# A change to a kernel

A Trainium2 kernel in raw Bass. Each change is traced through the code before it is run; then its result is given, and at the end why.

## The inputs

From the reference program:

~~~python
D_MODEL = 1024
BATCH = 1
SEQ = 256
DEPTH = 2
N_EVEN = (DEPTH + 1) // 2
N_ODD = DEPTH // 2
MLSTM_HEADS = 4
MLSTM_HEAD_DIM = 128
MLSTM_W = MLSTM_HEADS * MLSTM_HEAD_DIM
MLSTM_CHUNK = 128
CONV_K = 4
NSA_HEADS = 8
NSA_GROUPS = 2
NSA_HPG = NSA_HEADS // NSA_GROUPS
NSA_HEAD_DIM = 64
NSA_W = NSA_HEADS * NSA_HEAD_DIM
NSA_KV_W = NSA_GROUPS * NSA_HEAD_DIM
CMP_LEN = 32
CMP_STRIDE = 16
CMP_HIDDEN = 128
SEL_BLOCK = 64
SEL_TOPK = 16
WINDOW = 512
Q_BLOCK = 128
ROPE_THETA = 500000.0
ROPE_DIM = NSA_HEAD_DIM // 4
EVEN_MIX_W = MLSTM_W + NSA_W
MLSTM_SPLITS = (MLSTM_W,) * 5 + (MLSTM_HEADS, MLSTM_HEADS)
NSA_SPLITS = (NSA_W,) + (NSA_KV_W,) * 6 + (3 * NSA_HEADS, NSA_W)
MLSTM_COLS = sum(MLSTM_SPLITS)
NSA_COLS = sum(NSA_SPLITS)
EVEN_IN_COLS = MLSTM_COLS + NSA_COLS
HGRN_HEADS = 8
HGRN_HEAD_DIM = 128
HGRN_W = HGRN_HEADS * HGRN_HEAD_DIM
HGRN_CHUNK = 64
ODD_IN_COLS = 4 * HGRN_W
EPS = 1e-6
NEG = -1e30
DEPTH_2 = 1
N_META = 16
BLOCK = 128
HEAD_DIM = 64
D_FF = 2816
def setup_inputs(seed=0):
    out = dict(first_inputs(seed))
    for name, value in second_inputs(seed + 1).items():
        if name != "x":
            out[name + "_2"] = value
    return out
def setup_inputs(seed=0):
    import zlib
    import numpy as np
    out = dict(_drawn_inputs(seed))
    spreads = {}
    factors = {'mlstm_conv_b': 8.0,
     'mlstm_head_norm': 8.0,
     'nsa_q_norm': 8.0,
     'nsa_k_norm': 8.0,
     'cmp_k_pos': 8.0,
     'cmp_v_pos': 3.322,
     'hgrn_head_norm': 4.989,
     'ffn1_norm_2': 7.26,
     'mix_norm_2': 4.452,
     'rwkv_w_up_2': 4.806,
     'rwkv_k_k_2': 200.0,
     'rwkv_k_a_2': 3.846,
     'rwkv_lnx_w_2': 195.586,
     'rwkv_lnx_b_2': 194.794,
     'ffn2_norm_2': 27.916,
     'final_norm_2': 22.902}
    for name, (base, spread) in spreads.items():
        noise = np.random.default_rng([zlib.crc32(name.encode()), seed]).standard_normal(out[name].shape)
        drawn = base * np.exp(spread * noise) if base else spread * noise
        out[name] = __import__('jax').numpy.asarray(drawn.astype(out[name].dtype))
    for name, factor in factors.items():
        out[name] = (out[name] * factor).astype(out[name].dtype)
    return out
~~~

## The kernel

This version passes the check below. Parts that the changes do not touch are left out, as marked.

~~~python
from contextlib import ExitStack
import numpy as np
import concourse.bass as bass
from concourse import mybir
F32 = mybir.dt.float32
F32R = mybir.dt.float32r
BF16 = mybir.dt.bfloat16
U32 = mybir.dt.uint32
ALU = mybir.AluOpType
ACT = mybir.ActivationFunctionType
AX = mybir.AxisListType
P = 128
D = 1024
KT = D // P
T = 256
# ... lines 16 to 39 left out
U_EO = U_E + E_UNITS + C_UNITS
U_H = U_EO + KT
U_HO = U_H + H_UNITS
# ... lines 43 to 56 left out
H_F, H_Q, H_Z0, H_IV, H_Z1 = 0, 8, 16, 17, 25
# ... lines 58 to 70 left out
G_EO = G_E + E_UNITS
G_H = G_EO + KT
G_HO = G_H + H_UNITS
G_F1 = G_HO + KT
G_P = G_F1 + GU_UNITS + KT
# ... lines 76 to 79 left out
MM_BANKS = 4
# ... lines 81 to 93 left out
VEC, NVEC = _offsets([
    ("norm0", 8), ("norm1", 8), ("ffn1", 8), ("mix", 8), ("ffn2", 8), ("final", 8),
    ("ev_b", 35), ("conv_w", 32), ("conv_b", 8), ("mnorm", 4), ("nqk", 6), ("kcn", 1),
    ("fp_b", 8), ("qp_b", 8), ("z_b", 8), ("lb0", 8), ("lb1", 8), ("hnorm", 8),
# ... lines 98 to 167 left out
def pack(i):
# ... lines 169 to 257 left out
    col("qp_b", ob[2 * D:3 * D])
# ... lines 259 to 346 left out
def used_by(g):
# ... lines 348 to 352 left out
    for g0, u0, n in ((G_H, U_H, H_UNITS), (G_HO, U_HO, KT),
# ... lines 354 to 359 left out
def program(nc, stream, vec_d, row_d, mat_d, cst_d, x_d, out_d):
    with ExitStack() as ctx:
# ... lines 362 to 364 left out
        def S(name):
            for engine, names in ONCE.items():
                if name in names:
                    name = engine + "_once"
            if name not in sems:
                sems[name] = ctx.enter_context(nc.semaphore(name))
            return sems[name]
# ... lines 372 to 395 left out
        before = sb("before", [P, P])
        notyet_bf = sb("notyet_bf", [P, P], BF16)
        rstd = sb("rstd", [P, TT])
        rstd_tok = sb("rstd_tok", [P, 32])
        ps = ctx.enter_context(nc.psum_tensor("ps", [P, 8, 512], F32))
# ... lines 401 to 449 left out
        fQ = sb("fQ", [P, 8, T], at=hg)
        fZ = mixT[:, :, TM:TT]
# ... lines 452 to 461 left out
        fL = sb("fL", [P, FT, TT], F32R, at=ff)
        fth = sb("fth", [P, 4, TT], at=ff)
        fhalf = sb("fhalf", [P, TT], at=ff)
        ff.close()
        mx = ExitStack()
        pr = sb("pr", [P, 14, 1 + TT], at=mx)
        pA = sb("pA", [P, 4, TT], at=mx)
        pK = sb("pK", [P, 4, TT], at=mx)
        pT = sb("pT", [P, 4, TT], at=mx)
        yT = sb("yT", [P, 4, TT], at=mx)
        eL = sb("eL", [P, 4, 5], at=mx)
        state = sb("state", [P, 2, 4, 64], at=mx)
        AR = hT[:].rearrange("p (m w) t -> p m w t", w=2)
        BK = sq[:].rearrange("p (m w) t -> p m w t", w=2)
        att = ExitStack()
        pC = sb("pC", [P, 4, TT], at=att)
        pD = sb("pD", [P, 4, TT], at=att)
        sbq = sb("sbq", [P, 4, TT], at=att)
        sbk = sb("sbk", [P, 4, 3 * P], at=att)
        sbv = sb("sbv", [P, 4, 3 * P], at=att)
        sbvt = sb("sbvt", [P, 3, 512], at=att)
        zl = sb("zl", [P, 2, 432], at=att)
        zp = sb("zp", [P, 2, 432], at=att)
        zA = sb("zA", [P, 2, 432], at=att)
        pS = sb("pS", [P, 4, 1 + TT], at=att)
        att.close()
        rw = ExitStack()
        rA = sb("rA", [P, 17, 192], at=rw)
        rN0 = sb("rN0", [P, 17, 64], at=rw)
        rGI = sb("rGI", [P, 2, 17, 64], at=rw)
        rN = sb("rN", [P, 2, 17, 64], at=rw)
        rX = sb("rX", [P, 17, 64], at=rw)
        rWA = sb("rWA", [P, 17, P], at=rw)
        rUM = rWA
        tokv = sb("tokv", [P, 17, 64], at=rw)
        tokb = rN[:].rearrange("p w q t -> p (w q t)")[:, 0:2048].rearrange("p (w g) -> p w g", w=2)
        phi = sb("phi", [P, 3, 4, 64], at=rw)
        rR = rN0[:].rearrange("p q t -> p (q t)").rearrange("p (j t) -> p j t", j=4)
        rw.close()
        tail = pT[:].rearrange("p a b -> p (a b)")
        tailA = tail[:, 0:128].rearrange("p (w t) -> p w t", w=2)
        tailB = tail[:, 128:256].rearrange("p (w t) -> p w t", w=2)
        tailV = tail[:, 256:320]
        mx.close()
# ... lines 506 to 512 stand in the diff
            return ps[:, 4 + k % 3, 0:n] if tag == "norm0" else hT[:, k, c0:c0 + n]
        def sq_sum(tag, n):
            return ps[:, 6 if tag in LATE else 5, 0:n]
        def acts(tag):
            return (fxH[:], fxL[:]) if tag in ("second", "ffn2") else (aH[:], aL[:])
        def V(name, i=0):
            return vec[:, VEC[name] + i:VEC[name] + i + 1]
        def C(name, n=P, rows=P):
            at = CST[name]
            return cst[0:rows, at:at + n] if at < CST1 else cst1[0:rows, at - CST1:at - CST1 + n]
        def mid(ap, n):
            return ap.unsqueeze(1).broadcast_to([ap.shape[0], n, ap.shape[-1]])
        def end(ap, n):
            return ap.unsqueeze(2).broadcast_to([ap.shape[0], ap.shape[1], n])
        def in_order(eng, own):
            n = {}
            def step(ins, sem=own):
                key = next((e for e, names in ONCE.items() if sem in names), sem)
                n[key] = n.get(key, 0) + 1
                assert key == sem or once(sem)[1] == n[key], sem
                ins.then_inc(S(sem), 1)
                eng.wait_ge(S(sem), n[key])
            return step, n
        block = ctx.enter_context(nc.Block())
        @block.sync
        def _(sp):
            for k in range(0, KT, 2):
                sp.dma_start(xT[:, k:k + 2, :], x_d[:, k:k + 2, :]).then_inc(S(f"x_in{k // 2}"), 16)
            sp.dma_start(vec[:], vec_d).then_inc(S("early_in"), 16)
            sp.dma_start(cst[:, 0:2 * P], cst_d[:, 0:2 * P]).then_inc(S("early_in"), 16)
            for s in range(SLOTS):
                sp.dma_start(ring[:, s, :], stream[s]).then_inc(S(f"w_ready{s}"), 16)
            sp.dma_start(row[:], row_d.broadcast_to([P, NROW])).then_inc(S("consts_in"), 16)
            sp.dma_start(cst[:, 2 * P:], cst_d[:, 2 * P:CST1]).then_inc(S("consts_in"), 16)
            sp.dma_start(cst1[:], cst_d[:, CST1:NCST]).then_inc(S("consts_in"), 16)
            sp.dma_start(mat[:], mat_d).then_inc(S("consts_in"), 16)
            def refilled(r0, r1):
                with sp.Fori(r0, r1) as it:
                    for s in range(SLOTS):
                        sp.wait_ge(S("w_split"), it * SLOTS + (s + 1 - SLOTS))
                        sp.dma_start(ring[:, s, :], stream[it * SLOTS + s]).then_inc(S(f"w_ready{s}"), 16)
            def refilled_one(u):
                sp.wait_ge(S("w_split"), u - SLOTS + 1)
                if u - SLOTS - U_H in V_LOWS:
                    sp.wait_ge(S("w_split_v"), V_LOWS.index(u - SLOTS - U_H) + 1)
                sp.dma_start(ring[:, u % SLOTS, :], stream[u]).then_inc(S(f"w_ready{u % SLOTS}"), 16)
            rounds = N_UNITS // SLOTS
            v0, v1 = (U_H + V_LOWS[0]) // SLOTS + 1, (U_H + V_LOWS[-1]) // SLOTS + 2
# ... lines 561 to 571 left out
        def _(pool):
# ... lines 573 to 630 left out
            lows(even_unit(MASK_AT), U_H + 20)
            pool.wait_ge(S("key_log"), 2)
            for j in range(20, H_UNITS):
                if j in DECAYS_AT and j > 24:
                    decays(DECAYS_AT[j])
                if j in V_LOWS:
                    pool.wait_ge(S("w_split"), U_H + j)
                    pool.sem_inc(S("w_split"), 1)
                else:
                    low((U_H + j) % SLOTS, U_H + j)
# ... lines 641 to 649 left out
        def _(pe):
# ... lines 651 to 656 left out
            def weights(u):
                pe.wait_ge(S("w_split"), u + 1)
                if u - U_H in V_LOWS:
                    pe.wait_ge(S("w_split_v"), V_LOWS.index(u - U_H) + 1)
                return [w[:, u % SLOTS, :].rearrange("p (k n) -> p k n", n=P) for w in (whi, wlo)]
            def bank(g):
                if g >= MM_BANKS:
                    who = OWNER[g - MM_BANKS]
                    pe.wait_ge(S("drained_" + who), drained(who, g - MM_BANKS))
                return g % MM_BANKS
# ... lines 667 to 684 left out
            def token_pair(u, g, ready):
                pe.wait_ge(S("w_split"), u + 2)
                for v in (u, u + 1):
                    if v - U_H in V_LOWS:
                        pe.wait_ge(S("w_split_v"), V_LOWS.index(v - U_H) + 1)
# ... lines 690 to 833 left out
            def mlstm_back(h):
                pe.wait_ge(S("mlstm_st"), h + 1)
                if h == 0:
                    pe.wait_ge(S("att_o"), 8)
                    pe.wait_ge(S("drained_v"), drained("v", G_E + E_V + 3))
# ... lines 839 to 920 left out
            def project_halves():
                for h, half in enumerate(EO_HALVES):
                    for m in range(4):
                        wh, wl = weights(U_EO + 4 * h + m)
                        b = bank(G_EO + m) if h == 0 else (G_EO + m) % MM_BANKS
# ... lines 926 to 933 left out
            def hgrn_in():
                ready = ("norm_h", KT)
                feature_pair(U_H, G_H, TM, ready)
                norm("norm1", T)
                for j in range(2, H_UNITS - 1):
                    if j in H_PAIRS:
                        token_pair(U_H + j, G_H + j, ready)
                    elif j - 1 not in H_PAIRS:
                        feature_tile(U_H + j, G_H + j, TM, ready)
# ... lines 943 to 946 left out
            def diagonal():
                pe.wait_ge(S("lev_qk"), 1)
                for j in range(16):
                    h, tok = j // 2, slice(j % 2 * P, (j % 2 + 1) * P)
                    for q in range(0, P, 32):
                        at, to = slice(tok.start + q, tok.start + q + 32), (j % 8) * 64 + q % 64
                        m = mm(ps[q:q + 32, 4 + j // 8, to:to + 32], fK[:, h, at], fQ[:, h, at])
# ... lines 954 to 984 left out
            def hgrn():
# ... lines 986 to 999 left out
                feature_tile(U_H + H_UNITS - 1, G_H + H_UNITS - 1, TM, ("norm_h", KT))
            def ffn(tag, u0, g0, first, c0):
                d0 = drained("v", g0 - 1)
                xh, xl = acts(tag)
                def gate_up(it, f4):
                    for j in range(2 * f4, 2 * f4 + 2):
                        pe.wait_ge(S("w_split"), it * 8 + (u0 + j + 1))
                        pe.wait_ge(S("drained_v"), it * 8 + (d0 + j - 3))
                        s = (u0 + j) % SLOTS
                        for k in range(KT):
                            at = slice(k * P, (k + 1) * P)
                            m = mm3(ps[:, (g0 + j) % MM_BANKS, 0:TT - c0], whi[:, s, at], wlo[:, s, at], xh[:, k, c0:TT], xl[:, k, c0:TT],
# ... lines 1012 to 1024 left out
                for m in range(KT):
                    b = bank(g0 + GU_UNITS + m)
                    for k in range(FT):
# ... lines 1028 to 1031 left out
                        if m == 0:
                            pe.wait_ge(S("drained_v"), d0 + 2 * k + 2)
# ... lines 1034 to 1037 left out
            def mixed(h, m):
                wh, wl = weights(U_PO + 4 * h + m)
                b = (G_PO + m) % MM_BANKS
# ... lines 1041 to 1118 left out
            def rwkv():
# ... lines 1120 to 1191 left out
                pe.wait_ge(S("drained_v"), drained("v", G_P + P_UNITS - 1))
# ... lines 1193 to 1354 left out
        def _(act):
            step, act_n = in_order(act, "act_step")
            def func(out, in_, f, sem="act_step", **kw):
                step(nc.scalar.activation(out, in_, f, **kw), sem)
            LOG_EXP = "natural_log_exp_and_others"
            EXP_TANH = "exp_and_others"
            def square(tag, k, c0, n):
                if tag in LATE:
                    act.wait_ge(S("resid_x"), LATE.index(tag) * KT + k + 1)
                    func(acts(tag)[0][:, k, TM:TT], late_tile(k), ACT.Identity, "norm_hi", scale=V(tag, k))
# ... lines 1365 to 1367 left out
            def meta_high():
                for k in range(KT):
                    func(acts("ffn1")[0][:, k, 0:TM], xT[:, k, 0:TM], ACT.Identity, "meta_hi", scale=V("ffn1", k))
            def norm(tag, n):
                act.wait_ge(S("norm_ss"), NORMS.index(tag) + 1)
                r = ps[:, 7, 0:n] if tag == "norm0" else rstd[:, 0:n]
                func(r, ps[:, 7, 0:n], ACT.Ln, scale=1.0 / D, bias=eps[:, 0:1])
                func(r, r, ACT.Exp, "norm_rstd", scale=-0.5)
                if tag == "norm1":
                    func(rstd_tok[:], ps[:, 7, 320:352], ACT.Ln, scale=1.0 / D, bias=eps[:, 0:1])
# ... lines 1378 to 1400 left out
            def squares_behind(tag, u0, n_units, g0, c0, n):
# ... lines 1402 to 1404 left out
                for u in range(u0, u0 + n_units):
                    if u < u0 + n_units - 1:
                        ahead(u)
# ... lines 1408 to 1410 left out
                if tag in LATE:
                    ahead(u0 + n_units - 1)
                if tag == "norm1":
                    ahead_of(U_H, 2)
                norm(tag, n)
                if tag not in LATE:
                    ahead(u0 + n_units - 1)
            def ahead(u, it=0):
                if u + SLOTS >= N_UNITS:
                    return
                v = u + SLOTS
                act.wait_ge(S("w_used"), it * 8 + (u + 1))
                high(v, it)
# ... lines 1424 to 1426 left out
            def ahead_of(u0, n):
                for u in range(u0, u0 + n):
                    ahead(u)
            before_norm = {"norm1": ("drained_v", drained("v", G_EO - 1)), "ffn1": ("drained_v", drained("v", G_HO - 1)),
                           "mix": ("drained_v", drained("v", G_F1 + GU_UNITS - 1)), "ffn2": ("drained_v", drained("v", G_PO - 1)),
                           "final": ("drained_v", drained("v", G_F2 + GU_UNITS - 1))}
            def drain(g, out, width=T, bias=None, rows=P):
                act.wait_ge(S("w_used"), used_by(g))
                kw = {"bias": bias} if bias is not None else {}
                func(out, ps[0:rows, g % MM_BANKS, 0:width], ACT.Identity, "drained_a", **kw)
            def even_in():
# ... lines 1438 to 1446 left out
                for j in range(E_UNITS):
                    if E_QK <= j < E_QK + 8:
                        convolved(j)
                    elif E_OWNER[j] == "a":
                        drain(G_E + j, dst[j], bias=V("ev_b", j))
# ... lines 1452 to 1458 left out
                    ahead(even_unit(j))
# ... lines 1460 to 1473 left out
                    if j == 25:
                        act.wait_ge(S("drained_v"), drained("v", G_E + E_QK + 7))
# ... lines 1476 to 1486 left out
            def memory_out():
# ... lines 1488 to 1490 left out
                ahead(U_EO)
                act.wait_ge(*once("mh_ss"))
                r = ps[:, 4:8, 0:T]
                func(r, r, ACT.Ln, scale=1.0 / P, bias=eps[:, 0:1])
                func(r, r, ACT.Exp, "mh_rs", scale=-0.5)
                ahead(U_EO + 1)
# ... lines 1497 to 1499 left out
            def convolved(j):
                g, m = G_E + j, j - E_QK
                now = ps[:, g % MM_BANKS, 0:T]
                act.wait_ge(S("w_used"), used_by(g))
                func(now, now, ACT.Identity, bias=V("ev_b", j))
                func(qk[:, m, :], now, ACT.Identity, "conv_start", scale=V("conv_w", 4 * m + 3), bias=V("conv_b", m))
            def masks():
# ... lines 1507 to 1510 left out
                func(later_bf[:], C("nge"), ACT.Identity, "masks", scale=-BIG, bias=eps[:, 4:5])
            def queries_sq():
                func(rs[:], nqk[:], ACT.Square, "nqk_sq")
            def queries_rs():
                act.wait_ge(*once("nqk_ss"))
                for b in (4, 5, 7):
                    func(ps[:, b, :], ps[:, b, :], ACT.Ln, scale=1.0 / 64, bias=eps[:, 0:1])
                    func(ps[:, b, :], ps[:, b, :], ACT.Exp, "nqk_rs", scale=-0.5)
                    if b == 4:
                        ahead(U_C)
            def hidden():
                ahead_of(U_C + 1, C_UNITS - 1)
                func(hx[:, 1, :], ps[0:2 * NCMP, 6, 0:2 * P], ACT.Square)
                func(hx[:, 1, :], hx[:, 1, :], ACT.Identity, "hx_sq", scale=0.044715, bias=eps[0:2 * NCMP, 2:3])
# ... lines 1525 to 1534 left out
            def kc_rs():
                act.wait_ge(*once("kc_ss"))
                r = ps[:, 6, 256:256 + NCMP]
                func(r, r, ACT.Ln, scale=1.0 / 64, bias=eps[:, 0:1])
                func(r, r, ACT.Exp, "kc_rs", scale=-0.5)
            def forget_log():
# ... lines 1541 to 1543 left out
                func(ps[:, 7, 64:72], gl[:, 1, :], ACT.Ln, "log1p", bias=eps[:, 2:3])
# ... lines 1545 to 1552 left out
                    nc.scalar.dma_start(mE[i][:, :, 0:T], row(0, 2 * i, 2, 0)).then_inc(S("rows_in"), 16)
                    nc.scalar.dma_start(mE[i][:, :, T:T + P], row(0, 2 * i, 2, P)).then_inc(S("rows_in"), 16)
                nc.scalar.dma_start(mem[:], row(1, 0, 4, 0)).then_inc(S("rows_in"), 16)
            def gate_powers(h):
                act.wait_ge(S("rows_masked"), h // 2 + 1)
                e = mE[h // 2][:, h % 2, :]
                func(e[:, 0:T], e[:, 0:T], ACT.Exp, scale=-1.0, bias=gl[:, 5, h:h + 1])
                func(e[:, T:T + P], e[:, T:T + P], ACT.Exp, "mlstm_e", scale=-1.0, bias=gl[:, 5, 4 + h:5 + h])
            def log_table():
                nc.scalar.preload_act_table_set(LOG_EXP)
            def gates():
                nc.scalar.preload_act_table_set(EXP_TANH)
                func(small[:, :, 8:32], small[:, :, 8:32], ACT.Tanh, "gates_th", scale=0.5)
                func(th[:, 0:4, :], nz[:], ACT.Tanh, "nz_th", scale=0.5)
            def mlstm(m):
                if m >= 1:
                    act.wait_ge(S("mlstm_o"), m)
                    if m >= 3:
                        act.wait_ge(S("mlstm_h"), m - 2)
                    func(ps[:, 7, T:2 * T], ps[:, 7, T:2 * T], ACT.Abs, "mlstm_d")
                if m < 2:
                    gate_powers(m + 2)
            def weighted(p, turn):
                t = p - 1 if p <= 4 else 4 + 2 * (p - 5) + turn
                act.wait_ge(S("att_tr"), t + 1)
                if t >= 2:
                    act.wait_ge(S("att_av"), t - 1 if t < 6 else 4 + (t - 4) // 2)
                func(pt[:, t % 2, :], ps[:, 6 if t < 11 else 4, :], ACT.Copy, "att_pt")
            def attend(p):
                if p >= 1:
                    for turn in range(1 if p <= 4 else 2):
                        weighted(p, turn)
                if p < 8:
                    nk = P * (p // 4 + 1)
                    act.wait_ge(S("att_max"), p + 1)
                    for g in range(2):
                        for kind in range(2):
                            func(prob[:, p % 2, g, kind * T:kind * T + nk], ps[:, 4 + g, kind * T:kind * T + nk], ACT.Exp, "att_exp",
                                 bias=pst[:, p % 2, 0, 2 * g + kind:2 * g + kind + 1],
                                 accum_out=pst[:, p % 2, 1, 2 * g + kind:2 * g + kind + 1])
            def hgrn_in():
                nc.scalar.preload_act_table_set(EXP_TANH)
                for j in range(H_UNITS - 1):
                    now = ps[:, (G_H + j) % MM_BANKS, 0:T]
# ... lines 1597 to 1609 stand in the diff
                        act.wait_ge(S("f_scaled"), j + 1)
                        func(now, now, ACT.Tanh, "f_th", scale=0.5, bias=V("fp_b", j))
                    elif j < H_Z0:
                        if j >= 11:
                            gate_tanh(j - H_Q)
                    elif j == H_Z0 or j >= H_Z1:
                        m = 0 if j == H_Z0 else j - H_Z1 + 1
                        act.wait_ge(S("z_scaled"), m + 1)
                        func(now, now, ACT.Identity, bias=V("z_b", m))
                        func(fZ[:, m, :], now, ACT.Tanh, "z_th", scale=0.5)
                    if j in (8, 9, 10):
                        logarithms(j - 8)
                    if j in POWERS_AT:
                        powers((POWERS_AT[j],))
            def logarithms(part):
                gates, keys = [ps[:, 4 + 2 * i:6 + 2 * i, :].rearrange("p a b -> p (a b)") for i in range(2)]
                half = lambda t, i: t[:, 4 * i:4 * i + 4, :].rearrange("p a b -> p (a b)")
                if part == 0:
                    nc.scalar.preload_act_table_set(LOG_EXP)
                    act.wait_ge(S("drained_v"), drained("v", G_H + 7))
                    func(gates, half(fF, 0), ACT.Ln, "f_log")
                    func(keys, half(fK, 0), ACT.Ln, "k_log", bias=eps[:, 5:6])
                elif part == 1:
                    act.wait_ge(S("f_scan"), 1)
                    func(gates, half(fF, 1), ACT.Ln, "f_log")
                else:
# ... lines 1636 to 1643 stand in the diff
                    b = (LEVELS + (P,))[lev - 1]
                    d, o = [t.rearrange("p (n w) -> p n w", w=2 * b) for t in (dif[:, (lev - 1) % 2, :], qkl[:, lev % 2, :])]
                    act.wait_ge(S("lev_s"), copied_out(lev - 2, 1))
                    act.wait_ge(S("lev_d"), 2 * (lev - 1) if lev < 8 else 13)
                    func(o[:, :, 0:b], d[:, :, 0:b], ACT.Exp, "lev_e")
                    act.wait_ge(S("lev_qk"), lev)
                    queries = d if lev < 8 else fC.rearrange("p (n w) -> p n w", w=2 * b)
                    func(grown(lev), queries[:, :, b:], ACT.Exp, "lev_e")
            def hgrn():
                nc.scalar.preload_act_table_set(LOG_EXP)
                second = lambda k0, k1: mix_high("mix_x", KT + k0, range(k0, k1), TM, "second")
                r = [ps[:, 4 + 2 * i:6 + 2 * i, :].rearrange("p a b -> p (a b)") for i in range(2)]
                def square_of(j):
                    act.wait_ge(S("hg_o"), j + 1)
                    func(dif[:, 0, j * 512:(j + 1) * 512], ps[:, 4 + j, :], ACT.Square, "hg_sq")
                square_of(0)
                square_of(1)
                act.wait_ge(*once("hg_ss"))
                func(r[0], r[0], ACT.Ln, scale=1.0 / P, bias=eps[:, 0:1])
                square_of(2)
                func(r[0], r[0], ACT.Exp, "hg_rs", scale=-0.5)
                square_of(3)
                second(0, 1)
                act.wait_ge(*once("hg_ss2"))
                func(r[1], r[1], ACT.Ln, scale=1.0 / P, bias=eps[:, 0:1])
                func(r[1], r[1], ACT.Exp, "hg_rs2", scale=-0.5)
                second(1, 5)
                nc.scalar.preload_act_table_set(EXP_TANH)
                second(5, 6)
                act.wait_ge(S("z_biased"), 1)
                func(fZ[:, 7, :], ps[:, (G_HO - 1) % MM_BANKS, 0:T], ACT.Tanh, "z_th", scale=0.5)
                second(6, 8)
                ahead(U_HO - 1)
                meta_high()
            def ffn(u0, g0, first, c0):
                d0 = drained("v", g0 - 1)
                def gate(it, f4):
                    ahead(u0 + 2 * f4, it)
                    act.wait_ge(S("ffn_gate"), it * 4 + (first + f4 + 1))
                    act.wait_ge(S("drained_v"), it * 8 + (d0 + 2 * f4 + 1 - 8))
                    nc.scalar.activation(fth[:, f4, c0:TT], ps[:, (g0 + 2 * f4) % MM_BANKS, 0:TT - c0], ACT.Tanh,
                                         scale=0.5).then_inc(S("ffn_th"), 1)
                    ahead(u0 + 2 * f4 + 1, it)
                with act.Fori(0, FT // 4) as it:
# ... lines 1688 to 1692 left out
            def mixer_in():
                def lora():
                    act.wait_ge(S("drained_v"), drained("v", G_P + 1))
                    func(pr[0:32, 12, 1:1 + TT], pr[0:32, 12, 1:1 + TT], ACT.Tanh, "lora_th")
                    func(pr[:, 13, 1:1 + TT], pr[:, 13, 1:1 + TT], ACT.Tanh, "g_th", scale=0.5)
                def decay_rates():
                    act.wait_ge(*once("lora_w"))
                    for j in range(4):
                        func(pD[:, j, :], ps[:, 4 + j, 0:TT], ACT.Tanh, "decay_th" if j == 3 else "act_step", scale=0.5, bias=V("w0", j))
                def learning_rates():
                    act.wait_ge(*once("lora_a"))
                    for j in range(4):
                        func(pA[:, j, :], ps[:, 4 + j, 0:TT], ACT.Tanh, "a_th" if j == 3 else "act_step", scale=0.5, bias=V("a0", j))
# ... lines 1706 to 1709 left out
                def key_lengths():
                    act.wait_ge(*once("kk_n2"))
                    func(pT[:], pT[:], ACT.Ln, scale=2.0 ** 20)
                    func(pT[:], pT[:], ACT.Exp, "kk_rs", scale=-0.5, bias=eps[:, 3:4])
# ... lines 1714 to 1725 left out
                for j in range(P_UNITS):
                    act.wait_ge(S("w_used"), used_by(G_P + j))
                    now = ps[:, (G_P + j) % MM_BANKS, 0:TT]
                    if P_RWKV[j] is None:
                        kind, m = P_STICK[j]
                        func(stick[kind][:, m, 0:TT], now, ACT.Copy, "drained_a", scale=0.125 if kind == "q" else 1.0)
                    else:
                        if n_shift == 0:
                            act.wait_ge(S("sb_pad"), 3)
                        if n_shift >= 4:
                            before = [g for g in range(j) if P_RWKV[g] is not None][n_shift - 4]
                            act.wait_ge(S("drained_v"), drained("v", G_P + before))
                        func(pS[:, n_shift % 4, 1:1 + TT], now, ACT.Identity, "shift", scale=V("mu", P_RWKV[j]))
                        n_shift += 1
                    if j in P_Z:
# ... lines 1741 to 1744 left out
                        func(zl[:], zl[:], ACT.Ln, "sb_ln", bias=eps[:, 2:3])
# ... lines 1746 to 1755 left out
                    ahead(U_P + j)
# ... lines 1757 to 1762 left out
            def rwkv():
# ... lines 1764 to 1786 left out
                def for_outputs(k):
                    func(aH[:, k, TM:TT], mixT[:, k, TM:TT], ACT.Copy, "mix_first")
                    func(pK[:, k, TM:TT], pr[:, k, 1 + TM:1 + TT], ACT.Identity, "bonus_r", scale=V("r_k", k))
# ... lines 1790 to 1829 left out
                for p in range(2):
                    act.wait_ge(S("gn_var"), p + 1)
                    r = ps[:, 4 + p, :]
                    func(r, r, ACT.Ln, scale=1.0 / 64, bias=eps[:, 1:2])
                    func(r, r, ACT.Exp, "gn_rs", scale=-0.5)
                ahead(U_PO)
# ... lines 1836 to 1851 left out
        def _(dve):
            step, dve_n = in_order(dve, "dve_step")
            def tt(out, a, b, op, sem="dve_step"):
                step(nc.vector.tensor_tensor(out, a, b, op), sem)
# ... lines 1856 to 1860 left out
            def stt(out, a, s, b, op0, op1, sem="dve_step"):
                step(nc.vector.scalar_tensor_tensor(out=out, in0=a, scalar=s, in1=b, op0=op0, op1=op1), sem)
# ... lines 1863 to 1869 left out
            def norm(tag, c0, n, w):
# ... lines 1871 to 1881 left out
                for j in range(KT + lag):
                    if j < KT:
                        if first and j >= 3:
                            dve.wait_ge(S("norm_h"), j - 2)
                        nc.vector.scalar_tensor_tensor(out=normed(tag, j, c0, n), in0=xT[:, j, c0:c0 + n], scalar=V(w, j),
                                                       in1=ps[:, 7, 0:n] if first else rstd[:, 0:n], op0=ALU.mult, op1=ALU.mult)\
# ... lines 1888 to 1896 left out
                dve_n["norm_h"] = i + KT
                dve_n["norm_h"] = i + KT
# ... lines 1899 to 1918 left out
            def drain_pair(g, outs, off):
                dve.wait_ge(S("w_used"), used_by(g + 1))
                for j, out in enumerate(outs):
                    src = ps[:, (g + 1) % MM_BANKS, :].rearrange("p (t u n) -> p t u n", t=2, u=2)[:, :, j, :]
                    tt(out, src, mid(row[:, off + j * P:off + (j + 1) * P], 2), ALU.add, "drained_v")
            def convolved(j):
                g, m = G_E + j, j - E_QK
                dve.wait_ge(S("conv_start"), m + 1)
                for tap in range(3):
                    lag = 3 - tap
                    stt(qk[:, m, lag:T], ps[:, g % MM_BANKS, 0:T - lag], V("conv_w", 4 * m + tap), qk[:, m, lag:T], ALU.mult, ALU.add,
                        "drained_v" if tap == 2 else "dve_step")
            def even_in():
                between = {4: (small_columns,), 5: (forget,), 6: (gate_columns,), 8: (gate_maxima, compress), 10: (normalized, hidden),
                           11: (rotated,), 14: (kc_n,), 15: (kc_rot,), 18: (compressed,)}
                for j in range(E_UNITS):
# ... lines 1935 to 1949 left out
                    if j == 27:
                        dve.wait_ge(*once("qk_th"))
                        for m in range(2):
                            stt(qk[:, 4 * m:4 * m + 4, :], th[:, 4 * m:4 * m + 4, :], 1.0, qk[:, 4 * m:4 * m + 4, :], ALU.add, ALU.mult, "qk_ready")
# ... lines 1954 to 1960 left out
                dve.sem_inc(S("mix_x"), 4)
                dve_n["mix_x"] = 4
                dve.wait_ge(S("oz_th"), 2)
                stt(oz[:, 4:8, :], th[:, 4:8, :], 1.0, oz[:, 4:8, :], ALU.add, ALU.mult)
                dve.wait_ge(*once("mh_sq"))
                stt(hm[:], th[:, 0:4, :], 1.0, hm[:], ALU.add, ALU.mult)
                tt(hm[:], hm[:], oz[:, 4:8, :], ALU.mult)
                dve.wait_ge(*once("mh_rs"))
                now = lambda h: ps[:, 4 + h, 0:T]
                for h in range(5):
                    if h < 4:
                        stt(now(h), hm[:, h, :], V("mnorm", h), now(h), ALU.mult, ALU.mult, "mix_x")
                    if h >= 1:
                        dve.wait_ge(S("mix_hi"), h + 4)
                        tt(fxL[:, h - 1, TM:TT], now(h - 1), fxH[:, h - 1, TM:TT].bitcast(F32), ALU.subtract, "mix_split")
# ... lines 1976 to 1980 left out
            def forget():
                dve.wait_ge(*once("log1p"))
                stt(gl[:, 3, :], gl[:, 0, :], 0.0, ps[:, 7, 64:72], ALU.min, ALU.subtract, "logf")
# ... lines 1984 to 1993 left out
            def normalized():
                for j in range(6):
                    dve.wait_ge(S("nqk_rs"), j // 2 + 1)
                    r = ps[:, (4, 5, 7)[j // 2], (j % 2) * T:(j % 2 + 1) * T]
                    stt(nqk[:, j, :], nqk[:, j, :], V("nqk", j), r, ALU.mult, ALU.mult, "nqk_n")
# ... lines 1999 to 2006 left out
            def gated():
                dve.wait_ge(*once("nz_th"))
                stt(nz[:], th[:, 0:4, :], 1.0, nz[:], ALU.add, ALU.mult)
            def kc_n():
                dve.wait_ge(*once("kc_rs"))
                stt(kct[:, 2, :], kct[:, 0, :], V("kcn"), ps[:, 6, 256:256 + NCMP], ALU.mult, ALU.mult, "kc_n")
# ... lines 2013 to 2031 left out
            def hidden():
# ... lines 2033 to 2036 left out
                stt(hx[:, 0, :], hx[:, 2, :], 1.0, x, ALU.add, ALU.mult, "gelu_ready")
            def mlstm(m):
# ... lines 2039 to 2044 left out
                if m < 4:
                    dve.wait_ge(S("mlstm_e"), m + 1)
                    dve.wait_ge(S("mlstm_s"), m + 1)
                    stt(mST[:, m % 2, :], ps[:, 6, 0:384], 0.25 * P ** -0.5, mE[m // 2][:, m % 2, :], ALU.mult, ALU.mult, "mlstm_st")
# ... lines 2049 to 2080 left out
            def attend(p):
# ... lines 2082 to 2084 left out
                if p >= 1:
                    qo, io = (p - 1) // 4, (p - 1) % 4
                    dve.wait_ge(S("att_av"), p)
                    stt(mixT[:, 4 + io, TM + qo * P:TM + (qo + 1) * P], ps[:, 7, 0:P], 0.5, nz[:, io, qo * P:(qo + 1) * P],
# ... lines 2089 to 2103 left out
            def residual(tag, g0, c0, scale=1.0):
                wide = TT if tag in ("ffn1", "mix") else T
                for m in range(KT + 1):
                    if m < KT:
                        dve.wait_ge(S("w_used"), used_by(g0 + m))
                        out = ps[:, (g0 + m // 2) % MM_BANKS, (m % 2) * T:(m % 2 + 1) * T] if tag in ("norm1", "ffn2") else \
                            ps[:, (g0 + m) % MM_BANKS, 0:TT - c0]
                        if tag in ("mix", "final"):
                            tt(out, out, rstd[:, 0:TT - c0], ALU.mult)
                        if tag in LATE:
                            stt(late_tile(m), out, scale, xT[:, m, c0:TT], ALU.mult, ALU.add, "drained_v")
                            step(nc.vector.tensor_copy(xT[:, m, c0:TT], late_tile(m)), "resid_x")
                        else:
                            stt(xT[:, m, c0:TT], out, scale, xT[:, m, c0:TT], ALU.mult, ALU.add, "drained_v")
                    if tag in LATE and m >= 1:
                        low_half(tag, m - 1)
                    if 2 <= m <= SUMMED[tag]:
                        add_square(tag, m - 1, wide)
                if tag in LATE:
                    dve.wait_ge(S("norm_rstd"), NORMS.index(tag) + 1)
            def low_half(tag, k):
                high, low = [t[:, k, TM:TT] for t in acts(tag)]
                dve.wait_ge(S("norm_hi"), NORMS.index(tag) * KT + k + 1)
                stt(low, late_tile(k), V(tag, k), high.bitcast(F32), ALU.mult, ALU.subtract, "norm_h")
            def meta_low():
                for k in range(KT):
                    high, low = [t[:, k, 0:TM] for t in acts("ffn1")]
                    dve.wait_ge(S("meta_hi"), k + 1)
                    stt(low, xT[:, k, 0:TM], V("ffn1", k), high.bitcast(F32), ALU.mult, ALU.subtract, "meta_lo")
            def hgrn_in():
                for j in range(8):
                    now = ps[:, (G_H + j) % MM_BANKS, 0:T]
                    if j == 3:
                        step(nc.vector.memset(dif[:, 0, 0:4 * T], 1.0))
                        step(nc.vector.memset(dif[:, 0, 0:4 * T].rearrange("p (n w) -> p n w", w=P)[:, :, 0:1], 0.0))
                    dve.wait_ge(S("w_used"), used_by(G_H + j))
                    tt(now, now, rstd[:, 0:T], ALU.mult, "f_scaled")
                    dve.wait_ge(S("f_th"), j + 1)
                    ts(now, now, 1.0, -1.0, ALU.min, ALU.max)
                    ts(fK[:, j, :], now, 1.0, lbs[:, 3, j:j + 1], ALU.subtract, ALU.mult, "f_ready")
                    ts(fF[:, j, :], now, lbs[:, 1, j:j + 1], lbs[:, 2, j:j + 1], ALU.mult, ALU.add, "drained_v")
                scaled_query(0)
                scanned(0)
                subtracted(0)
                scaled_query(1)
                scanned(1)
# ... lines 2150 to 2160 stand in the diff
                odd = lambda t: t.rearrange("p (n w) -> p n w", w=2)[:, :, 1:]
                tt(odd(qkl[:, 1, :]), odd(fQ[:].rearrange("p a b -> p (a b)")), odd(fF[:].rearrange("p a b -> p (a b)")), ALU.mult, "lev_qk")
                step(nc.vector.memset(hA[:], 0.0))
                def scaled_gate(j):
                    dve.wait_ge(S("w_used"), used_by(G_H + j))
                    now = ps[:, (G_H + j) % MM_BANKS, 0:T]
                    tt(now, now, rstd[:, 0:T], ALU.mult, "z_scaled")
                def gated(j):
                    m = 0 if j == H_Z0 else j - H_Z1 + 1
                    twice_gated(G_H + j, fZ[:, m, :], "z_th", m)
                for j in range(H_Z0, H_UNITS):
                    if j == H_PAIRS[0]:
                        values(0)
                    gate = j not in H_PAIRS and j - 1 not in H_PAIRS
                    if gate and j < H_UNITS - 1:
                        scaled_gate(j)
                    if j in LEVEL_AT and LEVEL_AT[j] < 8:
                        lev = LEVEL_AT[j]
                        if lev == 0:
                            diagonal_banks()
                        elif lev < 4:
                            banks_of(lev)
                        if lev:
                            products(lev + 1)
                        if lev >= 4:
                            banks_of(lev)
                    if j - 1 in H_PAIRS[1:]:
                        values(j - 1 - H_IV)
                    if j == H_Z1 + 1:
                        gated(H_Z1)
                    if gate and j < H_UNITS - 2 and j != H_Z1:
                        gated(j)
                    for v in V_LOW_AT.get(j, ()):
                        low_of_unit(v)
            def values(m):
                g = G_H + H_IV + m
                if m == 0:
                    dve.wait_ge(*once("rstd_tok"))
                dve.wait_ge(S("w_used"), used_by(g + 1))
                for i in range(2):
                    both = ps[:, (g + 1) % MM_BANKS, :].rearrange("p (t n) -> p t n", t=2)
                    for tt_ in range(2):
                        stt(ivt[:, tt_, (m + i) * P:(m + i + 1) * P], both[:, tt_, i * P:(i + 1) * P], rstd_tok[:, 16 * tt_:16 * tt_ + 1],
                            row[:, ROW["iv"] + (m + i) * P:ROW["iv"] + (m + i + 1) * P], ALU.mult, ALU.add,
                            "drained_v" if tt_ else "dve_step")
# ... lines 2206 to 2218 stand in the diff
                step(nc.vector.tensor_tensor_scan(fC[:, i * 4 * T:(i + 1) * 4 * T], dif[:, 0, 0:4 * T], gates, 0.0,
                                                  ALU.mult, ALU.add), "f_scan")
            def subtracted(i):
                keys = ps[:, 6:8, :].rearrange("p b n -> p (b n)").rearrange("p (a b) -> p a b", a=4)
                dve.wait_ge(S("k_log"), i + 1)
                tt(fLK[:, 4 * i:4 * i + 4, :], keys, fC[:, i * 4 * T:(i + 1) * 4 * T].rearrange("p (a b) -> p a b", a=4),
                   ALU.subtract, "key_log")
            def low_of_unit(j):
                u = U_H + j
                dve.wait_ge(S("w_high"), u + 1)
                tt(wlo[:, u % SLOTS, :], ring[:, u % SLOTS, :], whi[:, u % SLOTS, :].bitcast(F32), ALU.subtract, "w_split_v")
            def twice_gated(g, out, ready, m):
                dve.wait_ge(S(ready), m + 1)
                stt(out, out, 1.0, ps[:, g % MM_BANKS, 0:T], ALU.add, ALU.mult, "drained_v")
            def diagonal_banks():
                for j in range(2):
                    dve.wait_ge(S("lev_s"), copied_out(0, j))
                    for q in range(0, P, 64):
                        half = slice(q, q + 64)
                        step(nc.vector.copy_predicated(hA[half, 4 * j:4 * j + 4, :, half].rearrange("p h t w -> p (h t) w"),
                                                       mid(C("ident")[half, half], 8).bitcast(U32),
                                                       ps[half, 4 + j, :].rearrange("p (n w) -> p n w", n=8)), "lev_a" if q else "dve_step")
            def banks_of(lev):
                b = LEVELS[lev - 1]
                m = C("hlev", 7 * P)[:, (lev - 1) * P:lev * P].rearrange("p (n m w) -> p n m w", n=1, w=2 * b)[:, :, :, b:]
                for j in range(2):
                    dve.wait_ge(S("lev_s"), copied_out(lev, j))
                    out = hA[:, 4 * j:4 * j + 4].rearrange("p h t (m w) -> p (h t) m w", w=2 * b)[:, :, :, b:]
                    src = ps[:, 4 + j, :].rearrange("p (n m w) -> p n m w", n=8, w=b)
                    step(nc.vector.copy_predicated(out, m.broadcast_to([P, 8, P // (2 * b), b]).bitcast(U32), src), "lev_a")
            def products(lev):
                b = (LEVELS + (P,))[lev - 1]
                view = lambda ap: ap.rearrange("p (n w) -> p n w", w=2 * b)
                o = view(qkl[:, lev % 2, :])
                flat = lambda t: view(t[:].rearrange("p a b -> p (a b)"))
                dve.wait_ge(S("lev_e"), 2 * (lev - 1))
                tt(o[:, :, b:], grown(lev), flat(fQ)[:, :, b:], ALU.mult, "lev_qk")
            def hgrn():
                for j in range(2):
                    dve.wait_ge(S("lev_s"), copied_out(8, j))
                    step(nc.vector.tensor_copy(hX[:, 4 * j:4 * j + 4, :], ps[:, 6 + j, :].rearrange("p (h w) -> p h w", h=4)), "lev_a")
                twice_gated(G_H + H_UNITS - 2, fZ[:, 6, :], "z_th", 6)
                head = lambda h: ps[:, 4 + h // 2, (h % 2) * T:(h % 2 + 1) * T]
                weighted = fQ[:, 7, :]
                for h in range(KT):
                    if h % 2 == 0:
                        dve.wait_ge(S("hg_sq"), h // 2 + 1)
                    if h < 7:
                        stt(fZ[:, h, :], head(h), V("hnorm", h), fZ[:, h, :], ALU.mult, ALU.mult, "hg_pz")
                    else:
                        ts(weighted, head(h), V("hnorm", h), None, ALU.mult, sem="hg_pz")
                def scaled(h):
                    tt(fZ[:, h, :], fZ[:, h, :], head(h), ALU.mult, "mix_x")
# ... lines 2272 to 2281 left out
                last = ps[:, (G_HO - 1) % MM_BANKS, 0:T]
                dve.wait_ge(S("w_used"), used_by(G_HO - 1))
                tt(last, last, rstd[:, 0:T], ALU.mult)
                ts(last, last, V("z_b", 7), None, ALU.add, sem="z_biased")
# ... lines 2286 to 2294 left out
                twice_gated(G_HO - 1, fZ[:, 7, :], "z_th", 7)
                tt(fZ[:, 7, :], fZ[:, 7, :], weighted, ALU.mult, "mix_x")
# ... lines 2297 to 2299 left out
            def ffn(u0, g0, first, c0):
                d0 = drained("v", g0 - 1)
                def pair(it, f4, f):
                    half, prod = fhalf[:, c0:TT], ps[:, (g0 + 2 * f4 + 1) % MM_BANKS, 0:TT - c0]
                    gate = ps[:, (g0 + 2 * f4) % MM_BANKS, 0:TT - c0]
                    dve.wait_ge(S("w_used"), it * 8 + (u0 + 2 * f4 + 1))
                    nc.vector.tensor_tensor(gate, gate, rstd[:, 0:TT - c0], ALU.mult).then_inc(S("ffn_gate"), 1)
                    dve.wait_ge(S("ffn_th"), it * 4 + (first + f4 + 1))
                    dve.wait_ge(S("drained_v"), it * 8 + (d0 + 2 * f4))
                    nc.vector.scalar_tensor_tensor(out=half, in0=fth[:, f4, c0:TT], scalar=1.0,
                                                   in1=gate, op0=ALU.add,
                                                   op1=ALU.mult).then_inc(S("drained_v"), 1)
                    dve.wait_ge(S("drained_v"), it * 8 + (d0 + 2 * f4 + 1))
# ... lines 2313 to 2317 left out
                    nc.vector.tensor_tensor(fL[:, f, c0:TT], prod, fH[:, f, c0:TT].bitcast(F32),
                                            ALU.subtract).then_inc(S("drained_v"), 1)
                    dve.wait_ge(S("drained_v"), it * 8 + (d0 + 2 * f4 + 2))
# ... lines 2321 to 2325 left out
                dve.wait_ge(S("drained_v"), d0 + GU_UNITS)
                dve_n["drained_v"] += GU_UNITS
                residual("mix" if first == 0 else "final", g0 + GU_UNITS, c0, 0.25)
            def mixer_in():
                k = pr[:, 4:8, 1:1 + TT]
                flat = lambda t: t[:].rearrange("p a b -> p (a b)")
                def raw_keys():
                    for j in range(4):
                        ts(pK[:, j, :], k[:, j, :], V("k_k", j), None, ALU.mult, sem="kk_raw" if j == 3 else "dve_step")
# ... lines 2335 to 2343 left out
                def keys():
                    dve.wait_ge(*once("kk_rs"))
                    tt(pK[:], pK[:], pT[:], ALU.mult)
                    for j in range(4):
                        ts(pT[:, j, :], pA[:, j, :], 1.0, V("k_a", j), ALU.subtract, ALU.mult)
                def scaled_keys():
                    stt(k, pT[:], 1.0, k, ALU.add, ALU.mult)
# ... lines 2351 to 2361 left out
                def alpha():
                    dve.wait_ge(*once("e_cx"))
                    stt(AR[:, :, 0, :], pK[:], -1.0, pD[:], ALU.mult, ALU.mult)
# ... lines 2365 to 2379 left out
                for j in range(P_UNITS):
                    i = P_RWKV[j]
                    if i is not None:
                        dve.wait_ge(S("shift"), n_shift + 1)
                        stt(pr[:, i, 1:1 + TT], ps[:, (G_P + j) % MM_BANKS, 0:TT], V("nmu", i), pS[:, n_shift % 4, 0:TT],
                            ALU.mult, ALU.add, "drained_v")
# ... lines 2386 to 2388 left out
                    if j in P_Z:
# ... lines 2390 to 2393 left out
                        stt(zp[:], ps[:, 4:6, 0:432], 0.0, zl[:], ALU.max, ALU.add, "sb_sp")
            def rwkv():
# ... lines 2396 to 2460 left out
                dve_n["mix_split"] = 2 * KT + 4
# ... lines 2462 to 2484 left out
                for j in range(4):
                    dve.wait_ge(S("gn_mean"), 2 * (j // 2) + 2)
                    stt(yT[:, j, TM:TT], two(4, j), -1.0 / 64, yT[:, j, TM:TT], ALU.mult, ALU.add, "gn_d")
                dve.wait_ge(S("gn_sq"), 4)
                dve.wait_ge(*once("g_out"))
                for j in range(4):
                    stt(yT[:, j, TM:TT], yT[:, j, TM:TT], V("lnx_w", j), two(6, j), ALU.mult, ALU.mult)
                    stt(pK[:, j, TM:TT], pK[:, j, TM:TT], V("lnx_b", j), two(6, j), ALU.add, ALU.mult)
# ... lines 2493 to 2526 left out
~~~

## The check

Each version is built for the chip and then run in the instruction-level simulator with its race detector on. The run must end, and the outputs must be finite and agree with the reference within bounds. A version can fail by a data race, a semaphore race, a deadlock, NaN or inf, wrong values, a read of memory that it has not written, or a refusal by the build. The simulator fills memory that was never written with NaN and refuses most reads of bytes that still belong to an earlier tile.

## Change 1, to the kernel above

~~~diff
--- before.py
+++ after.py
@@ -506,7 +506,7 @@
         def late_tile(m):
             return ps[:, 4 + m % 2, 0:T]
         def query(m):
-            return fZ[:, 1 + m, :] if m < 5 else ps[:, (G_H + H_Q + m) % MM_BANKS, 0:T]
+            return ps[:, 4 + m // 2, (m % 2) * T:(m % 2 + 1) * T]
         def grown(lev):
             return ps[:, 6:8, :].rearrange("p a b -> p (a b)").rearrange("p (n w) -> p n w", w=(LEVELS + (P,))[lev - 1])
         def normed(tag, k, c0, n):
@@ -1597,13 +1597,12 @@
                     if j >= 2 and j not in (12, 13, 14):
                         ahead(U_H + j)
                     if j == 11:
+                        ahead(U_H + 12)
                         nc.scalar.preload_act_table_set(EXP_TANH)
                         gate_tanh(0)
-                        ahead(U_H + 12)
-                        for m in (1, 2):
-                            gate_tanh(m)
+                        gate_tanh(1)
                         ahead(U_H + 13)
-                    if j == 12:
+                        gate_tanh(2)
                         ahead(U_H + 14)
                     act.wait_ge(S("w_used"), used_by(G_H + j))
                     if j < H_Q:
@@ -1636,8 +1635,10 @@
                     act.wait_ge(S("key_log"), 1)
                     func(keys, half(fK, 1), ACT.Ln, "k_log", bias=eps[:, 5:6])
             def gate_tanh(m):
+                if m == 0:
+                    act.wait_ge(S("f_scan"), 2)
                 act.wait_ge(S("q_scaled"), m + 1)
-                func(query(m), query(m), ACT.Identity, bias=V("qp_b", m))
+                func(query(m), fZ[:, 1 + m, :] if m < 4 else query(m), ACT.Identity, bias=V("qp_b", m))
                 func(fQ[:, m, :], query(m), ACT.Tanh, "q_th", scale=0.5)
             def powers(levels):
                 for lev in [n + 1 for n in levels]:
@@ -2150,11 +2151,14 @@
                 scaled_query(2)
                 subtracted(1)
                 scaled_query(3)
+                scaled_query(4)
+                scaled_query(5)
                 gated_query(0)
-                for m in range(4, 8):
-                    gated_query(m - 3)
-                    scaled_query(m)
-                for m in range(5, 8):
+                gated_query(1)
+                scaled_query(6)
+                gated_query(2)
+                scaled_query(7)
+                for m in range(3, 8):
                     gated_query(m)
                 dve.sem_inc(S("lev_qk"), 1)
                 dve_n["lev_qk"] = 1
@@ -2206,13 +2210,12 @@
             def scaled_query(m):
                 now = ps[:, (G_H + H_Q + m) % MM_BANKS, 0:T]
                 dve.wait_ge(S("w_used"), used_by(G_H + H_Q + m))
-                tt(query(m), now, rstd[:, 0:T], ALU.mult, "q_scaled")
-                if m < 5:
-                    dve.sem_inc(S("drained_v"), 1)
-                    dve_n["drained_v"] = dve_n["drained_v"] + 1
+                tt(fZ[:, 1 + m, :] if m < 4 else query(m), now, rstd[:, 0:T], ALU.mult, "q_scaled")
+                dve.sem_inc(S("drained_v"), 1)
+                dve_n["drained_v"] = dve_n["drained_v"] + 1
             def gated_query(m):
                 dve.wait_ge(S("q_th"), m + 1)
-                stt(fQ[:, m, :], fQ[:, m, :], 1.0, query(m), ALU.add, ALU.mult, "q_gated" if m < 5 else "drained_v")
+                stt(fQ[:, m, :], fQ[:, m, :], 1.0, query(m), ALU.add, ALU.mult, "q_gated")
             def scanned(i):
                 gates = ps[:, 4:6, :].rearrange("p a b -> p (a b)")
                 dve.wait_ge(S("f_log"), i + 1)
~~~

### Trace

1. Hunks in order.
 - `query(m)` becomes `ps[:, 4 + m // 2, (m % 2) * T:(m % 2 + 1) * T]`: m=0,1 in bank 4, m=2,3 in bank 5, m=4,5 in bank 6, m=6,7 in bank 7. It was fZ for m<5 and the matmul bank otherwise.
 - ACT `hgrn_in` at j == 11: `ahead(U_H+12)`, `gate_tanh(0)`, `gate_tanh(1)`, `ahead(U_H+13)`, `gate_tanh(2)`, `ahead(U_H+14)`. The last moved up from j == 12.
 - `gate_tanh`: new `f_scan >= 2` wait at m == 0. The Identity reads fZ for m<4 and writes `query(m)`.
 - DVE order becomes scaled 3, 4, 5, gated 0, 1, scaled 6, gated 2, scaled 7, gated 3..7.
 - `scaled_query`: destination fZ for m<4, PSUM for m>=4. `drained_v` is incremented for all eight.
 - `gated_query`: always signals `q_gated`.

2. Counts of `drained_v`. Before, m=0..4 incremented at the scaling and m=5..7 at the gating, eight in all. After, all eight increment at the scaling, in m order. The total is still eight, and `now` is no longer read after the increment, because later stages read fZ (m<4) or `query(m)` in banks 4 to 7. `sem_inc` follows `step`, which waits for the DVE result, so PE may reuse the matmul bank safely. `q_gated` now reaches 8 instead of 5, and its only waits are the ones that `step` adds on DVE.

3. Does the new placement overwrite the logarithms? Banks 4-5 hold `gates`, whose second half is written at j == 9 and read by `scanned(1)`, which increments `f_scan` to 2. ACT waits `f_scan >= 2` before its first write to bank 4. Banks 6-7 hold `keys`; `subtracted(1)` reads them and completes through `step` before `scaled_query(4)` writes bank 6. ACT's last write of `keys` precedes `k_log` 2, which `subtracted(1)` waits for. Both reuses are ordered.

4. Who takes the banks afterwards? PE `diagonal()` waits `lev_qk >= 1`, and that increment follows `gated_query(7)`. ACT's `grown(lev)` write to banks 6-7 waits `lev_qk >= lev`, at least 1. Those overwrites come after every query read.

5. Can the order deadlock? Unit U_H+13 (m=5) needs its matmul bank drained of G_H+9, which is `scaled_query(1)`. Unit U_H+14 needs G_H+10, `scaled_query(2)`; unit U_H+15 needs `scaled_query(3)`. None of these wants a tanh. At j == 11 ACT waits through `ahead(U_H+14)` for `w_used >= U_H+15`, which needs unit 14 and so `scaled_query(2)`, placed earlier on DVE than any `q_th` wait. `gated_query(2)` before `scaled_query(7)` needs `q_th` 3, and `gate_tanh(2)` needs only `q_scaled` 3 and `ahead(U_H+13)`. No cycle shows.

6. Operands. `scaled_query(4)` reads one PSUM tensor and rstd in SBUF and writes fp32 to PSUM. `gated_query` reads fQ in SBUF and one PSUM tensor. `gate_tanh` moves SBUF or PSUM to PSUM on ACT in fp32. All are legal, and fZ[:,1..4] is written by `tt` before `q_scaled` m+1.

7. Data of one query: scaled writes, `q_scaled`; ACT biases in place, then tanh into fQ, `q_th`; DVE gates. The chain is complete for each m, and the values are the intended ones. Bytes of different m are disjoint.

8. Are the banks ordered too, not just the bytes? Take bank 4. ACT runs `gate_tanh(0)`, raising `q_th` to 1, then at once `gate_tanh(1)`, whose only wait is `q_scaled >= 2`. Its Identity writes `ps[:, 4, 256:512]` and its Tanh reads them. DVE `gated_query(0)` waits `q_th >= 1` and reads `ps[:, 4, 0:256]`. DVE reaches it after `scaled_query(5)`, which waits for PE unit U_H+13; step 5 shows that unit does not need `gate_tanh(1)`. Nothing makes ACT wait for `q_gated`, and DVE asks only for 1, not 2. The two accesses cover all 128 partitions of one bank and are unordered.

9. The Trainium skill's PSUM page states that ScalarE and VectorE on one bank and quadrant at once raise PSUM_COLLISION even at disjoint columns, reads included. Could timing order step 8 by luck? On a chip it could possibly keep the two apart, if PE is late with unit 13, so the other banks matter.

10. Bank 5: `gate_tanh(3)` writes columns 256:512, needing `q_scaled` 4; `gated_query(2)` needs `q_th` 3 and reads columns 0:256. ACT's wait between them, `w_used` up to G_H+11's unit or U_H+15, says nothing of `gated_query(2)`.
 Bank 6: `gate_tanh(4)` needs `q_scaled` 5 and touches columns 0:256; `scaled_query(5)` on DVE writes columns 256:512 right after raising that count, waiting only for `w_used`. `gate_tanh(5)` writes 256:512 while `gated_query(4)`, waiting `q_th` 5, reads 0:256.
 Bank 7: `gate_tanh(6)` after `q_scaled` 7 meets `scaled_query(7)`, and `gate_tanh(7)` meets `gated_query(6)`. Every pair repeats the pattern.

11. Does the kernel respect bank order elsewhere? In `hgrn`, DVE waits `hg_sq >= h // 2 + 1` before reading `head(h)`, although ACT's `square_of` only reads that bank and writes `dif`. Through ACT's wait on `hg_o` it puts the read behind PE's writes, and it also separates two readers of one bank. The old `query` had every m in its own SBUF tile or its own matmul bank, so neighbouring m never met. The new one pairs them.

12. Weighing: counts, reuse of gates and keys, legality and progress close. The ACT/DVE meeting in banks 4 to 7 stays open at several places, without any semaphore between the sides. The forecast is a race report for a PSUM bank conflict, most likely at the first pairs of queries; the values themselves would be right.

Verdict before the run: it fails with a data race (chance of passing: 13 in 100).

### Result

The version failed with a data race.

~~~text
PsumBankConflict: PSUM bank conflict (core 0): DVE READ(ps) and the earlier Activation WRITE(ps) both use PSUM bank 4, partitions 0-31, and nothing orders them: the earlier instruction is Activation instruction #260 and engine DVE is only synchronized with Activation instructions through #259.
Prior Instruction I-9551 : ACT Activation wait:S[q_scaled]>=2 out=[dt.float32@ps_set+2304:[[4096, 128], [1, 256]]] in=[dt.float32@mixT_set+560:[[2176, 128], [1, 256]], dt.float32@vec_set+143:[[270, 128], [1, 1]], 1, 0] func=ActivationFunctionType.Identity  update:S[act_step]++1
Current Instruction I-11484 : DVE TensorScalarPtr wait:S[q_th]>=1 out=[dt.float32@fQ_set:[[2048, 128], [1, 256]]] in=[dt.float32@fQ_set:[[2048, 128], [1, 256]], 1, dt.float32@ps_set+2048:[[4096, 128], [1, 256]]] op0=AluOpType.add reverse0=False op1=AluOpType.mult reverse1=False apply_transpose=False is_tensor_scalar_addr=False is_scalar_tensor_tensor=True is_tensor_tensor_scan=False negate_second_output=False  update:S[q_gated]++1
~~~

## Trying a fix

Step 8 found this. I-9551 is `gate_tanh(1)` writing bank 4 at `ps_set+2304` after `q_scaled` 2; I-11484 is `gated_query(0)` reading `ps_set+2048` after `q_th` 1. Pairing m with m + 4 and scaling m + 4 after gating m orders all four banks, step 10's included.

~~~diff
--- before.py
+++ after.py
@@ -507,5 +507,5 @@
             return ps[:, 4 + m % 2, 0:T]
         def query(m):
-            return ps[:, 4 + m // 2, (m % 2) * T:(m % 2 + 1) * T]
+            return ps[:, 4 + m % 4, (m // 4) * T:(m // 4 + 1) * T]
         def grown(lev):
             return ps[:, 6:8, :].rearrange("p a b -> p (a b)").rearrange("p (n w) -> p n w", w=(LEVELS + (P,))[lev - 1])
@@ -1637,5 +1637,5 @@
             def gate_tanh(m):
                 if m == 0:
-                    act.wait_ge(S("f_scan"), 2)
+                    act.wait_ge(S("key_log"), 2)
                 act.wait_ge(S("q_scaled"), m + 1)
                 func(query(m), fZ[:, 1 + m, :] if m < 4 else query(m), ACT.Identity, bias=V("qp_b", m))
@@ -2152,12 +2152,8 @@
                 subtracted(1)
                 scaled_query(3)
-                scaled_query(4)
-                scaled_query(5)
-                gated_query(0)
-                gated_query(1)
-                scaled_query(6)
-                gated_query(2)
-                scaled_query(7)
-                for m in range(3, 8):
+                for m in range(4, 8):
+                    gated_query(m - 4)
+                    scaled_query(m)
+                for m in range(4, 8):
                     gated_query(m)
                 dve.sem_inc(S("lev_qk"), 1)
~~~

Each bank now passes from `gate_tanh(m)` through `q_th` to `gated_query(m)` and `scaled_query(m + 4)`, then through `q_scaled` to `gate_tanh(m + 4)`. Query 2 now enters bank 6, so `key_log` 2 guards the keys and, being later than `scanned(1)`, the gates too. Units 12 to 15 need only scalings 0 to 3, so no cycle shows. Left-out waits on `drained_v` remain the risk; a pass is likely. Chance of passing: 85 in 100.

The patched version passed the check.

The pass bears out step 8 and cures the fault: in each of banks 4 to 7, `q_th` and `q_scaled` now order both tenants, though the patched version was not run on a chip. Given up is `scaled_query(4)` and `scaled_query(5)` ahead of `gated_query(0)`, `scaled_query(6)` ahead of `gated_query(2)` and `scaled_query(7)` ahead of `gated_query(3)`. For queries 0 and 1, `key_log` 2 asks more than `f_scan` 2 did; no run tested that hunk alone. The forecast's doubt about left-out waits did not come true.

## Why change 1 failed

The check judges this conflict by PSUM bank and partitions, not by bytes. The Trainium skill's PSUM page gives the same rule for ScalarE and VectorE: a bank and quadrant shared at once gives errors, wrong reads or dropped writes, even at disjoint columns, so a chip can meet this fault when the accesses overlap in time. Before the change, queries 0 to 4 had separate `fZ` slices and 5 to 7 separate matmul banks.

The trace in hindsight. The trace's forecast was right. Steps 8 and 9 decided it, one with the pair and one with the bank rule. Step 7's "ACT biases in place" is false for m < 4: ACT reads `fZ[:, 1 + m, :]` and writes PSUM. Step 12's "without any semaphore between the sides" is false: `q_scaled` and `q_th` join them; missing was a chain through them that also orders the neighbouring query. Step 5's "needs only `q_scaled` 3" omits `f_scan >= 2`, ahead of it on ACT; no cycle follows. Step 10's pairs in banks 5, 6 and 7 were not reported; the patched version puts the two queries of each pair in different banks.

To carry over. When per-tile scratch moves from separate SBUF slices or matmul banks into shared PSUM banks, list each bank's tenants and check that any two of TensorE, ScalarE and VectorE that touch the same bank and quadrant are ordered across tenants, not merely for each tenant's own bytes.
